# A change to a kernel

A Trainium2 kernel in raw Bass. Each change is traced through the code before it is run; then its result is given, and at the end why.

## The inputs

From the reference program:

~~~python
D_MODEL = 2048
BATCH = 1
SEQ = 256
DEPTH = 1
DEC_BATCH = 8
DEC_SEQ = 8
PAST_LEN = 256
PAGE_SIZE = 128
F32 = jnp.float32
N_META = 16
RMS_EPS = 1e-6
M_H = 4
M_DK = 128
M_DV = 256
M_CHUNK = 64
F_BIAS_INIT = 3.0
A_H = 8
A_DH = 128
IDX_H = 16
IDX_D = 64
TOPK_MAX = 256
Q_BLOCK = 128
REL_BUCKETS = 32
REL_MAX_DIST = 128
PEER_H = 8
PEER_DQ = 256
N_KEYS = 128
N_EXPERTS = N_KEYS * N_KEYS
PEER_TOPK = 16
PEER_BLOCK = 128
IN_SPLITS = (M_H * M_DK, M_H * M_DK, M_H * M_DV, M_H * M_DV, M_H, M_H,
             A_H * A_DH, A_H * A_DH, A_H * A_DH, IDX_H * IDX_D, IDX_D, IDX_H)
P_IN = sum(IN_SPLITS)
MIX = M_H * M_DV + A_H * A_DH
kernel_name = 'mlstm_dsa_peer_hybrid_step'
_drawn_inputs = setup_inputs
def setup_inputs(seed: int = 0) -> dict:
    key = jax.random.key(seed)
    ks = jax.random.split(key, 24)
    n_pages = PAST_LEN // PAGE_SIZE
    n_used = DEC_BATCH * n_pages
    n_pool = n_used + max(1, n_used // 4)
    def nrm(k, shape, s):
        return jax.random.normal(k, shape, F32) * s
    page_table = jax.random.permutation(ks[8], n_pool)[:n_used].reshape(DEC_BATCH, n_pages).astype(jnp.int32)
    return {
        'x_prompt': nrm(ks[0], (BATCH, SEQ, D_MODEL), 1.0),
        'x_sample': nrm(ks[1], (DEC_BATCH, DEC_SEQ, D_MODEL), 1.0),
        'cache_k': nrm(ks[2], (DEPTH, n_pool, PAGE_SIZE, A_H, A_DH), 1.0),
        'cache_v': nrm(ks[3], (DEPTH, n_pool, PAGE_SIZE, A_H, A_DH), 1.0),
        'cache_kidx': nrm(ks[4], (DEPTH, n_pool, PAGE_SIZE, IDX_D), 1.0),
        'state_C': nrm(ks[5], (DEPTH, DEC_BATCH, M_H, M_DK, M_DV), 0.1),
        'state_n': nrm(ks[6], (DEPTH, DEC_BATCH, M_H, M_DK), 0.1),
        'state_m': nrm(ks[7], (DEPTH, DEC_BATCH, M_H), 1.0),
        'page_table': page_table,
        'meta_tokens': nrm(ks[9], (N_META, D_MODEL), 1.0),
        'rel_bias': nrm(ks[10], (REL_BUCKETS, A_H), 0.5),
        'final_norm_g': 1.0 + nrm(ks[11], (D_MODEL,), 0.02),
        'norm1_g': 1.0 + nrm(ks[12], (DEPTH, D_MODEL), 0.02),
        'w_in': nrm(ks[13], (DEPTH, D_MODEL, P_IN), D_MODEL ** -0.5),
        'b_i': nrm(ks[14], (DEPTH, M_H), 0.1),
        'b_f': F_BIAS_INIT + nrm(ks[15], (DEPTH, M_H), 0.1),
        'mh_norm_g': 1.0 + nrm(ks[16], (DEPTH, M_H * M_DV), 0.02),
        'w_out': nrm(ks[17], (DEPTH, MIX, D_MODEL), MIX ** -0.5),
        'norm2_g': 1.0 + nrm(ks[18], (DEPTH, D_MODEL), 0.02),
        'peer_wq': nrm(ks[19], (DEPTH, D_MODEL, PEER_H * PEER_DQ), D_MODEL ** -0.5),
        'peer_k1': nrm(ks[20], (DEPTH, PEER_H, N_KEYS, PEER_DQ // 2), (PEER_DQ // 2) ** -0.5),
        'peer_k2': nrm(ks[21], (DEPTH, PEER_H, N_KEYS, PEER_DQ // 2), (PEER_DQ // 2) ** -0.5),
        'peer_u': nrm(ks[22], (DEPTH, N_EXPERTS, D_MODEL), D_MODEL ** -0.5),
        'peer_v': nrm(ks[23], (DEPTH, N_EXPERTS, D_MODEL), PEER_H ** -0.5),
    }
def setup_inputs(seed=0):
    import zlib
    import numpy as np
    out = dict(_drawn_inputs(seed))
    spreads = {}
    factors = {'final_norm_g': 8.423, 'b_f': 8.0, 'mh_norm_g': 3.107, 'norm2_g': 3.274}
    for name, (base, spread) in spreads.items():
        noise = np.random.default_rng([zlib.crc32(name.encode()), seed]).standard_normal(out[name].shape)
        drawn = base * np.exp(spread * noise) if base else spread * noise
        out[name] = __import__('jax').numpy.asarray(drawn.astype(out[name].dtype))
    for name, factor in factors.items():
        out[name] = (out[name] * factor).astype(out[name].dtype)
    return out
~~~

## The kernel

This version passes the check below. Parts that the changes do not touch are left out, as marked.

~~~python
from contextlib import ExitStack
import numpy as np
import concourse.bass as bass
from concourse import mybir
ALU = mybir.AluOpType
ACT = mybir.ActivationFunctionType
F32 = mybir.dt.float32
I32 = mybir.dt.int32
U32 = mybir.dt.uint32
FR = mybir.dt.float32r
AX_X = mybir.AxisListType.X
P = 128
D = 2048
KC = D // P
META, SEQ, SB, ST = 16, 256, 8, 8
TP = META + SEQ
TS = SB * ST
T = TP + TS
N = SEQ + TS
MH, DK, DV = 4, 128, 256
AH, DH = 8, 128
IH, ID = 16, 64
TOPK_P = 64
PAST, PAGE = 256, 128
TOPK_S = (PAST + ST) // 4
KS = PAST + ST
QW = AH * ST // 2
QG = AH // 2 * (QW + ST)
NK = 128
PH, PK = 8, 16
BUCKETS = 32
EPS = 1e-6
NEG = -1.0e30
GONE = -3.0e38
C_MQ, C_MK, C_MV, C_MO = 0, 512, 1024, 2048
C_IG, C_FG = 3072, 3076
C_AQ, C_AK, C_AV, C_IQ, C_IK, C_IW = 3080, 4104, 5128, 6152, 7176, 7240
J_MQ, J_MK, J_MV, J_MO, J_AQ, J_AK, J_AV, J_IQ = 0, 4, 8, 16, 24, 32, 40, 48
NJ = 56
TILES = NJ + 2
SLOTS = [*range(J_IQ, J_IQ + 8), *range(J_IQ)]
IX_FIRST = 18
NO_META = {*range(J_MQ, J_MQ + 4), *range(J_MO, J_MO + 8), *range(J_AQ, J_AQ + 8), *range(J_IQ, J_IQ + 8)}
NAT = [(0, 128), (128, 128), (256, 16), (TP, TS)]
XTILES = [(0, 128), (128, 128), (256, 80)]
NTILES = [(0, 128), (128, 128), (256, 64)]
BTW = 400
# ... lines 48 to 53 stand in the diff
HSTEPS = 6
POINTS_B = 2 * KC + 3 + 4 + 2 * KC + 1 + 8
LD = 256
SMALL_LOADS = 11
SM_W = (128, 80)
SM = 208
def bucket_of(rel):
    rel = np.maximum(rel, 0)
    half = BUCKETS // 2
    nf = np.maximum(rel, 1).astype(np.float32)
    scale = np.float32(np.log(128 / half))
    large = half + (np.log(nf / np.float32(half)).astype(np.float32) / scale * np.float32(BUCKETS - half)).astype(np.int32)
    return np.where(rel < half, rel, np.minimum(large, BUCKETS - 1))
def constants():
    p = np.arange(P)
    out = {}
    out["ident"] = np.eye(P)
    out["ones"] = np.ones((P, P))
    out["iota"] = np.tile(np.arange(P), (P, 1))
    s = np.arange(TP)
    out["causal_p"] = np.stack([np.where(s[None] <= META + 128 * i + p[:, None], 0, NEG) for i in range(2)], 1).reshape(P, -1)
    t = META + np.arange(SEQ)
    out["decay_p"] = np.stack([np.where(c + p[:, None] <= t[None], 0, NEG) for c, _ in NAT[:3]], 1).reshape(P, -1)
    r = np.arange(TS)
    same = r[:, None] // ST == r[None] // ST
    out["decay_s"] = np.where(same & (r[:, None] <= r[None]), 0, NEG)
    ks = np.arange(KS)
    out["causal_s"] = np.where(ks[None] <= PAST + (r % ST)[:, None], 0, NEG)
    out["head_row"] = (np.arange(MH)[:, None, None] == np.arange(MH)[None, :, None]).repeat(P, 2).reshape(MH, -1)
    out["spread_h"] = np.arange(IH)[:, None] == (p // ST)[None]
    out["same_t"] = (p % ST)[:, None] == np.tile(np.arange(ST), SB)[None]
    ht = np.arange(AH * ST)
    out["pick_b"] = ((r // ST)[:, None, None] == np.arange(SB)[None, :, None]) & ((r % ST)[:, None, None] == (ht % ST)[None, None])
    out["pick_b"] = out["pick_b"].reshape(TS, -1)
    out["flip"] = np.eye(P)[::-1]
    out["flip_t"] = np.kron(np.eye(AH), np.eye(ST)[::-1])
    out["bucket_hot"] = np.arange(BUCKETS)[:, None] == bucket_of(271 - np.arange(RW))[None]
    at, packed, col = {}, [], 0
    for name, a in out.items():
        at[name] = (col, a.shape)
        packed.append(np.pad(a.astype(np.float32), ((0, P - a.shape[0]), (0, 0))))
        col += a.shape[1]
    return at, np.concatenate(packed, 1)
def plan_jobs():
    jobs = []
    for i in range(3):
        jobs += [("x", i, q) for q in range(KC // 4)]
    early = [(key, n % 8) for n, key in enumerate(jobs)] + [(("gcols",), 4), (("bias", 0), 5), (("bias", 1), 6)] + [(("bt", h), 4 + h % 4) for h in range(AH)]
    early += [(("wcol",), 4)] + [(("ix", *divmod(k, IH)), 4 + (k + 1) % 4) for k in range(2 * IH)]
    jobs = [("natki",)]
    jobs += [("nat", i, q) for i in range(4) for q in range(7)]
    jobs += [("cols",), ("n0",), ("bs",)]
    for h in range(MH):
# ... lines 107 to 112 left out
    jobs += [("nout",)]
    for i in range(2):
        jobs += [("wrep",)] if i else []
        for h in range(AH + 3):
            jobs += [("aL", i, h)] if h < AH else []
            jobs += [("sI", h)] if h < SB and i else []
            jobs += [("aP", i, h - 2)] if 2 <= h < AH + 2 else []
            jobs += [("sScore",)] if h == AH and i else []
            jobs += [("aO", i, h - 3)] if h >= 3 else []
    jobs = early + [(key, n % 8) for n, key in enumerate(jobs)]
    lane = 0
    for q in range(SB + 2):
        for key, at_ in (("sL", q), ("sP", q - 1)):
            if 0 <= at_ < SB:
                jobs.append(((key, at_), lane % 6))
                lane += 1
    jobs.append((("sQ",), lane % 6))
    jobs += [(("sO",), 6), (("sT2",), 5)]
    query_jobs = lambda t: [(("qt", t, 0), 0), (("qt", t, 1), 1), (("pS", t, 0), 2), (("qt", t, 2), 3), (("pS", t, 1), 0),
                            (("qt", t, 3), 1), (("pS", t, 2), 2), (("pS", t, 3), 3)]
    pair_jobs = lambda key: [((key, t, 2 * f + d), 2 * (t - 1) + d) for f in range(2) for t in (1, 2) for d in range(2)]
    jobs += [(("wo", 0, d), d) for d in range(4)] + [(("xt", 0, q), 4 + q) for q in range(4)]
    jobs += [(("wq", 0, 0), 0), (("wq", 0, 1), 1), (("qt", 0, 0), 4), (("pS", 0, 0), 6), (("qt", 0, 1), 5), (("wq", 0, 2), 2), (("wq", 0, 3), 3),
             (("pS", 0, 1), 7), (("qt", 0, 2), 0), (("qt", 0, 3), 1), (("pS", 0, 2), 2), (("pS", 0, 3), 3)]
    jobs += pair_jobs("wo") + [(("xt", t, q), q) for t in (1, 2) for q in range(4)]
    jobs += pair_jobs("wq") + query_jobs(1) + query_jobs(2)
    order, home, turn, used = {}, {}, {}, [0] * 8
    for n, (key, b) in enumerate(jobs):
        order[key], home[key], turn[key] = n, b, used[b]
        used[b] += 1
    return order, home, turn
def build(nc, a, o, consts, const_at):
    JOB, HOME, TURN = plan_jobs()
    ctx = ExitStack()
    base = 16512
    def at(name, offset, shape, dt=F32):
        return nc.alloc_sbuf_tensor_at(name, shape, dt, offset=base + offset, align_bytes=4)
    def sem(name):
        return ctx.enter_context(nc.semaphore(name))
    UV_DR = a["peer_uv"]
    ROUNDS = [PH * PK, PH * PK, PH * PK // 2]
    FIRST = [0, PH * PK, 2 * PH * PK]
    TOTAL = sum(ROUNDS)
    COLS = [P, P, TS]
    def tile_of(r):
        t = 0 if r < FIRST[1] else 1 if r < FIRST[2] else 2
        return t, r - FIRST[t]
    def rounds_by(point):
        return min(point, POINTS_B) * 3 // 2 + max(0, point - POINTS_B)
    def full_read(eng, n):
        part, k = n // KC, n % KC
        if k == KC - 1:
# ... lines 165 to 189 stand in the diff
        sp.wait_ge(S["iqz_done"], 1)
        full_rows(a["w_out"][0], 0, range(3))
        xp, xs = a["x_prompt"][0], a["x_sample"].rearrange("b t d -> (b t) d")
        yp, ys = o["y_prompt"][0], o["y_sample"].rearrange("b t d -> (b t) d")
        take(sp, ("sP", SB - 1))
        full_rows(a["w_out"][0], 0, range(3, KC // 2))
        evacuated(sp, ("sT2",))
        sp.dma_start(h1[0][:], xp[0:P]).then_inc(S["xr_in"], 16)
        full_rows(a["w_out"][0], 0, range(KC // 2, KC))
        broadcast(g2, a["norm2_g"][0], "g2_in")
        full_rows(a["peer_wq"][0], 1, range(KC // 2))
        sp.dma_start(kT12[:], a["keys"].rearrange("d (n k) -> d n k", n=2 * PH)).then_inc(S["keys_in"], 16)
        full_rows(a["peer_wq"][0], 1, range(KC // 2, KC))
        take(sp, ("wq", 0, 3))
# ... lines 204 to 212 stand in the diff
        for d in range(4):
            part = slice(512 * d, 512 * d + 512)
            sp.wait_ge(S["y_done"], 3 + d)
            out(ys[:, part], h1[2][0:TS, part])
    def tail_tensor(pe, open_bank, close, flip):
        def add_rows(r):
            t, j = tile_of(r)
            w = COLS[t]
            if j == 0:
                if t == 0:
                    banks_idle(pe, ("pS", 0, 3), range(4, 8))
                elif t == 1:
                    banks_idle(pe, ("pS", 2, 3), range(4))
                elif t == 2:
                    pe.wait_ge(S["y_done"], 1)
                for d in range(4):
                    pe.matmul(accs[t][d][0:w, :], ident[:, 0:w], h1[t][:, 512 * d:512 * d + 512], start=True, stop=False, skip_group_check=True)
            pe.wait_ge(S["diag_done"], r + 1)
            pe.wait_ge(row_in[r % NG], 16 * (r // NG + 1))
            for d in range(4):
                mm = pe.matmul(accs[t][d][0:w, :], diag[r % ND][:, 0:w], rows_in[r % NG][:, D + 512 * d:D + 512 * d + 512],
                               start=False, stop=(j == ROUNDS[t] - 1), skip_group_check=True)
            mm.then_inc(S["acc_done"], 1)
        def sample_turn():
            b = open_bank(("sT2",))
            evacuated(pe, ("sO",))
            for c in range(AH // 2):
                mm = flip(b[:, c * P:(c + 1) * P], outS[:, c * DH:(c + 1) * DH], P)
            close(mm)
        def query(t, q, what):
            b = open_bank((what, t, q))
            evacuated(pe, (("wq" if what == "qt" else "qt"), t, q))
            for n in range(4):
                part = slice((4 * q + n) * P, (4 * q + n + 1) * P)
                if what == "qt":
                    mm = flip(b[:, n * P:(n + 1) * P], qqn[t][:, part], P)
                else:
                    mm = pe.matmul(b[:, n * P:(n + 1) * P], x2T[t][:, 4 * q + n, :], kT12[:, 4 * q + n, :], start=True, stop=True)
            close(mm)
        def first_query(k):
            if k == KC - 4:
                query(0, 0, "qt")
            elif k == KC - 3:
                pe.wait_ge(S["keys_in"], 16)
                query(0, 0, "pS")
            elif k == KC - 2:
                query(0, 1, "qt")
        def product(part, lhs, beside):
            key = ("wo", "wq")[part % 2]
            if part < 2:
                outs = [open_bank((key, 0, d)) for d in range(4)]
                if part == 0:
                    pe.wait_ge(S["lhs_lo"], 1)
                def cell(k, d):
                    n = KC * part + k
                    pe.wait_ge(S["wk_lo"], n + 1)
                    cols = slice(512 * d, 512 * d + 512)
                    pe.matmul(outs[d][:], lh[:, k, :], wfh[n % NH][:, cols], start=(k == 0), stop=False)
                    pe.matmul(outs[d][:], ll[:, k, :], wfh[n % NH][:, cols], start=False, stop=False)
                    mm = pe.matmul(outs[d][:], lh[:, k, :], wfl[n % NF][:, cols], start=False, stop=(k == KC - 1))
                    if k == KC - 1:
                        close(mm)
                    elif d == 3:
                        mm.then_inc(S["wk_used"], 1)
                for k in range(KC - 4):
                    if part and k % 4 == 0:
                        evacuated(pe, ("xt", 0, k // 4))
                    for d in range(4):
                        cell(k, d)
                    if k == 0 and part == 0:
                        sample_turn()
                if part:
                    evacuated(pe, ("xt", 0, 3))
                for d in range(2):
                    for k in range(KC - 4, KC - 1):
                        cell(k, d)
                for d in range(2):
                    cell(KC - 1, d)
                for k in range(KC - 4, KC):
                    for d in (2, 3):
                        cell(k, d)
                    if part and k < KC - 1:
                        beside(k)
                return
# ... lines 297 to 310 stand in the diff
            tiles = ((0,), (1, 2))[g]
            if g:
                pe.wait_ge(S["mix_dup"], 1)
            product(2 * g, (mixB, mix2), beside)
            for _ in range(3):
                beside()
            for t in tiles:
                for q in range(4):
                    b = open_bank(("xt", t, q))
                    pe.wait_ge(S["x2n_done"], 4 * t + q + 1)
                    for n in range(4):
                        mm = flip(b[:, n * P:(n + 1) * P], x2n[t][:, (4 * q + n) * P:(4 * q + n + 1) * P], P)
                    close(mm)
                    if q % 2:
                        beside()
            if g == 0:
                product(1, (), first_query)
                for q, what in ((1, "pS"), (2, "qt"), (3, "qt"), (2, "pS"), (3, "pS")):
                    query(0, q, what)
                return
            evacuated(pe, ("xt", tiles[-1], 3))
            product(2 * g + 1, [x2T[t] for t in tiles], beside)
            beside()
            for t in tiles:
                for q, what in ((0, "qt"), (1, "qt"), (0, "pS"), (2, "qt"), (1, "pS"), (3, "qt"), (2, "pS"), (3, "pS")):
                    query(t, q, what)
                    if what == "pS":
                        beside()
        project(0, lambda: None)
        point, done = [0], [0]
        def beside():
            point[0] += 1
            while done[0] < rounds_by(point[0]) - 1:
                add_rows(done[0])
                done[0] += 1
        project(1, beside)
        while done[0] < TOTAL:
            add_rows(done[0])
            done[0] += 1
    def weight_high(act, n):
# ... lines 351 to 360 stand in the diff
            nc.scalar.activation(gate[t][:, h, :], gate[t][:, h, :], ACT.Exp, accum_out=gsum[t][:, h:h + 1]).then_inc(S["gate_exp"], 1)
        def row_squares(t):
            w = COLS[t]
            act.wait_ge(S["acc_done"], FIRST[t] + ROUNDS[t])
            for d in range(4):
                ins = nc.scalar.activation(h1[t][0:w, 512 * d:512 * d + 512], accs[t][d][0:w, :], ACT.Square, accum_out=ssq[0:w, d:d + 1])
            ins.then_inc(S["sums_sq"], 1)
        def row_root(t):
            w = COLS[t]
            act.wait_ge(S["sums_ms"], t + 1)
            nc.scalar.activation(ssq[0:w, 0:1], ssq[0:w, 0:1], ACT.Sqrt).then_inc(S["sums_rms"], 1)
        def one_gelu(r):
            t, j = tile_of(r)
            act.wait_ge(S["dot_done"], r + 1)
            nc.scalar.activation(dots[t % 2][:, j:j + 1], dots[t % 2][:, j:j + 1], ACT.Gelu).then_inc(S["gelu_done"], 1)
            if t and j == 0:
                row_squares(t - 1)
            if t and j == 1:
                row_root(t - 1)
        def evacuate(key, dst):
            b = take(act, key)
            give(nc.scalar.copy(dst, b[:] if len(dst.shape) == 2 else b[:].rearrange("p (n w) -> p n w", n=4)), key)
        def project(g, beside):
            tiles = ((0,), (1, 2))[g]
            def squares_of(t, d):
                evacuated(act, ("wo", t, d))
                part = slice(512 * d, 512 * d + 512)
                return nc.scalar.activation(x2n[t][:, part], h1[t][:, part], ACT.Square, accum_out=nst[t][:, d:d + 1])
            if g == 0:
                for n in range(3, KC):
                    weight_high(act, n)
                nc.scalar.activation(nst[0][:, 6:7], ident[:, 0:1], ACT.Sqrt)
                for d in range(2):
                    squares_of(0, d)
                for n in range(KC, KC + 2):
                    weight_high(act, n)
                for d in range(2, 4):
                    ins = squares_of(0, d)
                ins.then_inc(S["norm_sq"], 1)
            else:
                for f in range(2):
                    for _ in range(KC):
                        beside()
                    for t in tiles:
                        for d in range(2):
                            ins = squares_of(t, 2 * f + d)
                ins.then_inc(S["norm_sq"], 1)
            beside()
            act.wait_ge(S["norm_ms"], g + 1)
            for t in tiles:
                ins = nc.scalar.activation(nst[t][:, 4:5], nst[t][:, 4:5], ACT.Sqrt)
            ins.then_inc(S["norm_rms"], 1)
            beside()
            beside()
            for t in tiles:
                for q in range(4):
                    if g:
                        evacuate(("xt", t, q), x2T[t][:, 4 * q:4 * q + 4, :])
                    else:
                        b = take(act, ("xt", 0, q))
                        nc.scalar.copy(lh[:, 4 * q:4 * q + 4, :], b[:].rearrange("p (n w) -> p n w", n=4)).then_inc(S["lhs_hi"], 1)
                    if q % 2:
                        beside()
            if g == 0:
                for n in range(KC + 2, 2 * KC):
                    weight_high(act, n)
                for q, what in ((0, "wq"), (1, "wq"), (0, "qt"), (0, "pS"), (1, "qt"), (2, "wq"), (3, "wq"),
                                (1, "pS"), (2, "qt"), (3, "qt"), (2, "pS"), (3, "pS")):
                    if what == "wq":
                        evacuate((what, 0, q), qqn[0][:, 512 * q:512 * q + 512])
                    else:
                        evacuate((what, 0, q), (x2T if what == "qt" else sc)[0][:, 4 * q:4 * q + 4, :])
                return
            else:
                for f in range(2):
                    for _ in range(KC):
                        beside()
                    if f == 0:
                        act.wait_ge(S["e_done"], PH)
                    for t in tiles:
                        for d in range(2 * f, 2 * f + 2):
                            evacuate(("wq", t, d), qqn[t][:, 512 * d:512 * d + 512])
            beside()
            for t in tiles:
                for q, what in ((0, "qt"), (1, "qt"), (0, "pS"), (2, "qt"), (1, "pS"), (3, "qt"), (2, "pS"), (3, "pS")):
                    evacuate((what, t, q), (x2T if what == "qt" else sc)[t][:, 4 * q:4 * q + 4, :])
                    if what == "pS":
                        beside()
        project(0, lambda: None)
        exp_gate(0, 0)
        point, done = [0], [0]
        gate_at = {HSTEPS * h - 1: (0, h) for h in range(1, PH)}
        for t in (1, 2):
            gate_at.update({POINTS_B + HSTEPS * (PH * (t - 1) + h) + 5: (t, h) for h in range(PH)})
        def beside():
            point[0] += 1
            while done[0] < min(rounds_by(point[0]), TOTAL):
                one_gelu(done[0])
                done[0] += 1
# ... lines 460 to 467 left out
    def tail_pool(pool):
        take(pool, ("wq", 0, 3))
# ... lines 470 to 481 left out
    def tail_vector(dve, link):
# ... lines 483 to 495 left out
        def head_step(t, h, u):
# ... lines 497 to 501 left out
            elif u == 2:
# ... lines 503 to 505 left out
            elif u == 3:
                next_pair(sums, pair, cand[:])
                nc.vector.tensor_tensor(gate[t][:, h, :], sums[:], sums[:, 0:1].to_broadcast([P, PK]), ALU.subtract).then_inc(S["best_done"], 1)
# ... lines 509 to 511 left out
            elif u == 4:
# ... lines 513 to 535 left out
        def row_mean(t):
# ... lines 537 to 539 left out
            nc.vector.tensor_scalar(ssq[0:w, 0:1], yst[0:w, 0:1], 1.0 / D, EPS, ALU.mult, ALU.add).then_inc(S["sums_ms"], 1)
        def row_out(t):
# ... lines 542 to 544 left out
            dve.wait_ge(S["gf_in"], 16)
            for d in range(4):
                part = slice(512 * d, 512 * d + 512)
                ins = nc.vector.scalar_tensor_tensor(h1[t][0:w, part], accs[t][d][0:w, :], yst[0:w, 1:2], gf[0:w, part], ALU.mult, ALU.mult)
                if t == 2 or d == 3:
                    ins.then_inc(S["y_done"], 1)
        def one_dot(r):
            t, j = tile_of(r)
            dve.wait_ge(row_in[r % NG], 16 * (r // NG + 1))
            u = rows_in[r % NG][:, 0:D]
# ... lines 555 to 561 left out
        def project(g, beside):
            tiles = ((0,), (1, 2))[g]
            def add_input(t, d):
                part = slice(512 * d, 512 * d + 512)
                b = take(dve, ("wo", t, d))
                give(nc.vector.tensor_tensor(h1[t][:, part], h1[t][:, part], b[:], ALU.add), ("wo", t, d))
# ... lines 568 to 588 left out
            for t in tiles:
                link(nc.vector.tensor_reduce(nst[t][:, 5:6], nst[t][:, 0:4], AX_X, ALU.add))
                ins = nc.vector.tensor_scalar(nst[t][:, 4:5], nst[t][:, 5:6], 1.0 / D, EPS, ALU.mult, ALU.add)
# ... lines 592 to 595 left out
            for t in tiles:
                link(nc.vector.reciprocal(nst[t][:, 5:6], nst[t][:, 4:5]))
                for q in range(4):
                    part = slice(512 * q, 512 * q + 512)
                    nc.vector.scalar_tensor_tensor(x2n[t][:, part], h1[t][:, part], nst[t][:, 5:6], g2[:, part], ALU.mult, ALU.mult).then_inc(S["x2n_done"], 1)
            if g == 0:
                for q in range(4):
                    b = take(dve, ("xt", 0, q))
                    dve.wait_ge(S["lhs_hi"], q + 2)
                    give(nc.vector.tensor_tensor(ll[:, 4 * q:4 * q + 4, :], b[:].rearrange("p (n w) -> p n w", n=4),
                                                 lh[:, 4 * q:4 * q + 4, :].bitcast(F32), ALU.subtract), ("xt", 0, q))
# ... lines 607 to 624 left out
        def beside():
            point[0] += 1
            last = min(rounds_by(point[0]), TOTAL)
            step = True
            while done[0] < last or step:
                r, done[0] = done[0], min(done[0] + 1, last)
                if r < last:
                    one_dot(r)
                if done[0] == last:
# ... lines 634 to 636 left out
                if r < last:
# ... lines 638 to 650 left out
    with ctx:
# ... lines 652 to 657 left out
        PR = 29696
        CH = T * 4
        projT = at("projT", PR, [P, NJ, T])
        xnat = at("xnat", PR, [P, 3, D])
        WR = PR + NJ * CH
        wring = [at(f"wring{s}", WR + s * 16384, [P, KC, LD]) for s in range(2)]
        mixA, mixB = [at(f"mix{n}", WR + 33024 + 8192 * n, [P, KC, P]) for n in range(2)]
        mixC = at("mixC", WR + 33024 + 16384, [P, KC, TS])
        mix = (mixA, mixB, mixC)
        NR = WR + 33024 + KC * CH
        mv_nat = at("mv_nat", NR, [P, 4, MH, DV + 1])
        av_nat = at("av_nat", NR + 16448, [P, 4, AH * DH])
        mk_nat = at("mk_nat", WR + 16448, [P, 4, MH * DK])
        g1 = at("g1", 8192, [P, D])
        squares = at("squares", 16384, [P, D])
        grow = at("grow", 6016, [56, P])
        xnh = at("xnh", NR + 512, [P, KC, T], FR)
        xnl = at("xnl", WR + 33024, [P, KC, T], FR)
        wh = [at(f"wh{s}", NR + 22016 + 8192 * s, [P, KC, P], FR) for s in range(2)]
        wl = [at(f"wl{s}", WR + s * 16384, [P, KC, LD], FR) for s in range(2)]
# ... lines 678 to 682 left out
        C0 = [at(f"C0_{s}", WR + s * 8224, [P, SB, DV + 1]) for s in range(2)]
# ... lines 684 to 700 left out
        cc = WR + 31232
# ... lines 702 to 712 left out
        pages = at("pages", small + 40, [1, SB * 2], I32)
        nrow = at("nrow", small + 104, [SB * MH, P])
        relb = at("relb", small + 616, [BUCKETS, AH])
        npr = at("npr", small + 648, [P, MH])
        nsa = at("nsa", small + 664, [P, SB * MH])
        nout = at("nout", WR + 33024 + 20480, [SB * MH, P])
        ML = PR + J_MV * CH
        decay = at("decay", ML, [P, 3, SEQ])
        gated = at("gated", ML + 3072, [P, 3, SEQ])
        hnorm = [at(f"hnorm{s}", ML + 6144 + 1024 * s, [P, DV]) for s in range(2)]
        kw = at("kw", ML + 8192, [P, 3, DK])
        cout = at("cout", ML + 9728, [P, DV])
        AV = PR + J_AV * CH
        qz = at("qz", AV, [P, SB, TS // 2 + ST])
        kwz = at("kwz", AV + 2304, [TS, SB, DK])
        relu = [at(f"relu{s}", AV + 6400 + s * 1088, [P, TP]) for s in range(3)]
        hnormS = at("hnormS", AV + 6400, [TS, DV])
        decayS = at("decayS", WR + 54016, [TS, TS])
        gatedS = at("gatedS", WR + 54272, [TS, TS])
        TS0 = NR + 32832
        sqS = at("sqS", TS0 + 3296, [TS, DV])
        stM = at("stM", TS0 + 4320, [TS, 3])
        MX = WR + 33024
        natk = [at(f"natk{s}", MX + s * 2048, [P, 512]) for s in range(2)]
        nki = at("nki", MX + 8320, [P, 4, ID])
        bt = at("bt", 8192, [P, AH, BTW])
        logit = [at(f"logit{s}", PR + 1088 * s, [P, TP]) for s in range(3)]
        probT = [at(f"probT{s}", PR + 3264 + s * 1536, [P, 3, P]) for s in range(2)]
        SI = PR + 16384
        iqz = at("iqz", WR + 24640, [P, SB, P])
        kiT = at("kiT", SI + 4096, [P, SB, KS])
        reluS = at("reluS", WR, [P, SB, KS])
        wz = at("wz", TS0, [P, SB * (TS + ST)])
        kT = [at(f"kT{s}", o_, [P, AH, KS]) for s, o_ in enumerate((NR, 113408))]
        pz = at("pz", 92672, [P, 2, AH, 2 * TS - ST])
        vpage = [at(f"vpage{s}", o_, [P, 2, AH * DH]) for s, o_ in enumerate((PR, PR + 8192, SI))]
        pzn = at("pzn", NR + 38400, [TS, AH, TS])
        newS = at("newS", NR + 40448, [AH * ST, TS])
        same8 = at("same8", NR + 40704, [TS, SB])
        qpad = at("qpad", 100352, [P, NQ, 2 * QG])
        scoreS = at("scoreS", 134752, [TS, KS])
        keepS = at("keepS", TS0 + 4352, [TS, KS])
        biasS = at("biasS", 133696, [AH * ST, KS])
        top8S = at("top8S", TS0 + 5408, [TS, 8])
        logitS = [at(f"logitS{s}", AV + 2304 + s * 1056, [AH * ST, KS]) for s in range(2)]
        stS = at("stS", AV + 4416, [AH * ST, 4])
        outS = at("outS", 8192, [P, AH * DH // 2])
        h1 = [at(f"h1_{n}", 8192 + 8192 * n, [P, D]) for n in range(3)]
        rows_in = [at(f"rows_in{n}", 32768 + 16384 * n, [P, 2 * D]) for n in range(NG)]
        diag = [at(f"diag{n}", 98304 + 512 * n, [P, P]) for n in range(ND)]
        wk = [at(f"wk{n}", 100352 + 4096 * n, [P, HD]) for n in range(NW)]
        full_at = [100352 + 8192 * n for n in range(3)] + [62464 + 8192 * n for n in range(3)]
# ... lines 765 to 770 stand in the diff
        sums = at("sums", TK, [P, PK])
        pair = at("pair", TK + 64, [P, PK], U32)
        best = at("best", TK + 128, [P, 2, PK])
        besti = at("besti", TK + 256, [P, 2, PK], U32)
        bestf = at("bestf", TK + 384, [P, 2, PK])
        place = at("place", TK + 512, [P, 2, PK], U32)
        placef = at("placef", TK + 640, [P, 2, PK])
        slot = at("slot", TK + 768, [P, 2, PK])
        cand = at("cand", TK + 896, [P, PK * PK])
        equal = at("equal", TK + 1920, [P, PK, PK])
        gsum = [at(f"gsum{n}", TK + 2944 + 32 * n, [P, PH]) for n in range(3)]
        ssq = at("ssq", TK + 3040, [P, 4])
        yst = at("yst", TK + 3056, [P, 4])
        nst = [at(f"nst{n}", TK + 3072 + 32 * n, [P, 8]) for n in range(3)]
        ident2 = at("ident2", TK + 3168, [P, TS])
        gf = at("gf", WR + 33024, [P, D])
        mix2 = at("mix2", 128512, [P, KC, P])
        x2n = [at(f"x2n{n}", 154368 + 8192 * n, [P, D]) for n in range(3)]
        x2T = [at(f"x2T{n}", o_, [P, KC, P]) for n, o_ in enumerate((178944, WR + 33024 + 8192, 128512))]
        qqn = [at(f"qqn{n}", o_, [P, D]) for n, o_ in enumerate((187136, 178944, 187136))]
        sc = [at(f"sc{n}", o_, [P, 2 * PH, NK]) for n, o_ in enumerate((187136, 178944, 187136))]
        kT12 = at("kT12", 195328, [P, 2 * PH, NK])
        g2 = at("g2", 203520, [P, D])
        expert = [at(f"expert{n}", 2048 + 512 * n, [P, PH * PK], I32) for n in range(3)]
        gate = [at(f"gate{n}", 3584 + 512 * n, [P, PH, PK]) for n in range(3)]
        dots = [at(f"dots{n}", 5120 + 512 * n, [P, PH * PK]) for n in range(2)]
        expert2 = at("expert2", small, [P, PH * PK // 2], I32)
        gate2 = at("gate2", small + 256, [P, PH * PK // 2])
        bank = [ctx.enter_context(nc.psum_tensor(f"bank{i}", [P, 512], F32)) for i in range(8)]
        accs = [bank[4:8], bank[0:4], bank[4:8]]
        rb_dram = nc.dram_tensor("rb_dram", (AH, RW), F32).ap()
        bank_free = [sem(f"bank_free{i}") for i in range(8)]
        mm_ready = sem("mm_ready")
        S = {n: sem(n) for n in (
            "const_in", "ki_sent", "v_sent", "m_sent", "nsa_done", "small_in", "x_in0", "x_in1", "x_in2", "g1_in", "mean_done", "rms_done",
            "gate_rows", "bhot_in", "bt_in", "act_step", "vec_step", "square", "square_used",
            "rnorm_sqrt", "rnorm_done", "xn_done", "xnh_done", "xnl_done", "w_hi", "w_lo", "w_in0", "w_in1",
            "proj_mm", "proj_lo", "proj_hi", "gates", "gates_ln", "rows_done", "rows_exp", "ones_set",
            "decay_done", "kw_done", "hn", "ssq", "rms", "cout_sent", "c_in0", "c_in1", "c_sent0", "c_sent1",
            "qz_zero", "kwz_done", "natk_sent0", "natk_sent1", "out_sent", "row_sent", "relu_used", "logit_done",
            "exp_done", "prob_done", "iqz_zero", "iqz_done", "ki_in", "iqz_half", "sO_done", "pz_zero", "knew_done", "wz_done", "keepS_done",
            "qpad_zero", "qpad_done", "k_in0", "k_in1", "v_in0", "v_in1", "v_in2", "logitS_done", "expS_done", "probS_done",
            "best_done", "gate_exp", "e_done", "wk_used", "wk_hi", "wk_lo", "lhs_hi", "lhs_lo", "xr_in", "g2_in", "keys_in", "norm_sq", "norm_ms", "norm_rms",
            "x2n_done", "mix_dup", "c_rows",
            "dot_done", "gelu_done", "diag_done", "acc_done", "sums_sq", "sums_ms", "sums_rms", "y_done", "gf_in",
        )}
        row_in = [sem(f"row_in{n}") for n in range(NG)]
        wk_in = [sem(f"wk_in{n}") for n in range(NW)]
        wf_in = [sem(f"wf_in{n}") for n in range(NF)]
        def take(eng, key):
            eng.wait_ge(mm_ready, JOB[key] + 1)
            return bank[HOME[key]]
        def give(ins, key):
# ... lines 824 to 826 left out
        def banks_idle(eng, key, which=range(8)):
# ... lines 828 to 843 left out
        def _(sp):
# ... lines 845 to 862 left out
            sp.dma_start(g1[:], bass.AP(tensor=g.tensor, offset=g.offset, ap=[[0, P], [1, D]])).then_inc(S["g1_in"], 16)
# ... lines 864 to 868 left out
            for r, g in ((0, a["norm1_g"][0]), (16, a["norm2_g"][0]), (32, a["final_norm_g"])):
# ... lines 870 to 907 left out
            for i, (_, w_) in enumerate(NAT):
                sp.dma_start(rows_out("kidx", i), nki[0:w_, i, :]).then_inc(S["ki_sent"], 16)
            for i, (_, w_) in enumerate(NAT):
# ... lines 911 to 973 left out
        def _(pe):
# ... lines 975 to 1004 left out
            for i, (_, w) in enumerate(XTILES):
# ... lines 1006 to 1040 left out
            for i, (c, w) in enumerate(NAT):
                mm = flip(b[0:w, ID * i:ID * i + ID], ikT[0:ID, c:c + w], ID)
            close(mm)
            for i, (c, w) in enumerate(NAT):
                for q, j in enumerate((J_MV, J_MV + 4, J_AV, J_AV + 4, J_AK, J_AK + 4, J_MK)):
# ... lines 1046 to 1052 left out
            for j, (c, w) in enumerate(NAT):
                mm = flip(b[0:w, MH * j:MH * j + MH], crow[:, c:c + w], MH)
            for j, (c, w) in enumerate(NTILES):
# ... lines 1056 to 1199 left out
        def _(act):
# ... lines 1201 to 1211 left out
            def token_high(i):
                c, w = XTILES[i]
                for q in range(4):
                    b = take(act, ("x", i, q))
                    nc.scalar.copy(xnh[:, 4 * q:4 * q + 4, c:c + w], b[:, 0:4 * w].rearrange("p (n w) -> p n w", n=4)).then_inc(S["xnh_done"], 1)
            def high(n):
# ... lines 1218 to 1222 left out
                nc.scalar.copy(wh[n % 2][:, :, 0:w], wring[b % 2][:, :, P * (n % 2):P * (n % 2) + w]).then_inc(S["w_hi"], 1)
            def tile_out(n):
                act.wait_ge(S["proj_mm"], n + 1)
                t0 = tile_tokens(n)
                if n == 0:
                    ins = nc.scalar.copy(ikT[:], bank[0][:, 0:T])
                elif n == 1:
                    ins = nc.scalar.mul(iwT[:], bank[1][64:64 + IH, 0:T], scale_i)
                else:
                    ins = nc.scalar.copy(projT[:, SLOTS[n - 2], t0:T], bank[n % 4][:, t0:T])
# ... lines 1233 to 1247 left out
            for n in range(TILES + 2):
# ... lines 1249 to 1259 left out
                elif n == 9:
# ... lines 1261 to 1263 left out
                elif n == 38:
                    name, count = evacuated_by(2 + SLOTS.index(J_MO + 7))
# ... lines 1266 to 1268 left out
            for i, (_, w) in enumerate(NAT):
                ins = nc.scalar.copy(nki[0:w, i, :], b[0:w, ID * i:ID * i + ID])
            give(ins, ("natki",))
            for i, (_, w) in enumerate(NAT):
                for q in (2, 3, 4, 5):
# ... lines 1274 to 1277 left out
                    give(nc.scalar.copy(dst, b[0:w, :]), ("nat", i, q))
            for h in range(MH):
                evacuated(act, ("mR", h))
                for j in range(3):
                    part = decay[0:NAT[j][1], j, SINCE[j]:SEQ]
                    ins = nc.scalar.activation(part, part, ACT.Exp)
# ... lines 1284 to 1298 left out
            for i in range(2):
                for h in range(AH + 3):
# ... lines 1301 to 1311 left out
                    if 2 <= h < AH + 2:
                        k = i * AH + h - 2
                        b = take(act, ("aP", i, h - 2))
                        nc.scalar.copy(probT[k % 2][:, 0:1 + i, :], b[:, 0:(1 + i) * P].rearrange("p (n w) -> p n w", n=1 + i))
                        give(nc.scalar.copy(probT[k % 2][0:META, 1 + i, :], b[0:META, (1 + i) * P:(2 + i) * P]), ("aP", i, h - 2))
                    if h >= 3:
                        b = take(act, ("aO", i, h - 3))
                        give(nc.scalar.copy(mix[i][:, AH + h - 3, :], b[:, 0:P]), ("aO", i, h - 3))
            act.wait_ge(S["pz_zero"], 1)
            act.wait_ge(S["m_sent"], 32)
            nc.scalar.copy(lh[:], mixA[:]).then_inc(S["lhs_hi"], 1)
            for q in range(SB + 1):
# ... lines 1324 to 1327 left out
                if q:
# ... lines 1329 to 1332 left out
                    give(nc.scalar.copy(pz[:, 0:2, :, TS - ST:TS], b[:, 0:2 * AH * ST].rearrange("p (n h t) -> p n h t", n=2, h=AH)), ("sP", n))
# ... lines 1334 to 1336 left out
            give(nc.scalar.copy(outS[:], b[:]), ("sO",))
            weight_high(act, 2)
            b = take(act, ("sT2",))
            give(nc.scalar.copy(mixC[:, AH:2 * AH, :], b[:].rearrange("p (h t) -> p h t", h=AH)), ("sT2",))
# ... lines 1341 to 1386 left out
        def _(dve):
# ... lines 1388 to 1392 left out
            def row_scale(i):
# ... lines 1394 to 1396 left out
                nc.vector.tensor_scalar(r, r, 1.0 / D, EPS, ALU.mult, ALU.add).then_inc(S["mean_done"], 1)
# ... lines 1398 to 1401 left out
            def token_low(i):
                c, w = XTILES[i]
                for q in range(4):
                    b = take(dve, ("x", i, q))
                    dve.wait_ge(S["xnh_done"], 4 * i + q + 1)
                    give(nc.vector.tensor_tensor(xnl[:, 4 * q:4 * q + 4, c:c + w], b[:, 0:4 * w].rearrange("p (n w) -> p n w", n=4),
                                                 xnh[:, 4 * q:4 * q + 4, c:c + w].bitcast(F32), ALU.subtract), ("x", i, q))
            def low(n):
                w = tile_width(n)
                dve.wait_ge(S["w_hi"], n + 1)
                part = slice(P * (n % 2), P * (n % 2) + w)
                ring = n // 2 % 2
                nc.vector.tensor_tensor(wl[ring][:, :, part], wring[ring][:, :, part], wh[n % 2][:, :, 0:w].bitcast(F32), ALU.subtract).then_inc(S["w_lo"], 1)
# ... lines 1415 to 1431 left out
            def gate_rows():
                link(nc.vector.tensor_tensor(rrow[:], bcum[:], mrow[:], ALU.subtract))
                nc.vector.tensor_tensor(crow[:], li[:], bcum[:], ALU.subtract)
# ... lines 1435 to 1462 left out
            for n in range(TILES + 2):
# ... lines 1464 to 1473 left out
                elif n == 3:
                    gate_inputs()
                elif n == 5:
                    dve.wait_ge(S["gates_ln"], 1)
                    link(nc.vector.scalar_tensor_tensor(lf[:], mrow[:], 0.0, tmp[:], ALU.min, ALU.subtract))
                    link(nc.vector.memset(tmp[:], 0.0))
                    scans([(0, TP, 0.0)])
                elif n == 6:
                    scans([(TP + ST * q, ST, m0[:, q:q + 1]) for q in range(SB)])
                elif n == 7:
                    gate_rows()
                elif 10 <= n < 10 + AH:
                    b = take(dve, ("bt", n - 10))
                    give(nc.vector.tensor_copy(bt[:, n - 10, :], b[:, 0:BTW]), ("bt", n - 10))
                elif 48 <= n < 56:
# ... lines 1489 to 1492 left out
                elif n == IX_FIRST:
# ... lines 1494 to 1503 left out
            for i, (_, w) in enumerate(NAT):
# ... lines 1505 to 1510 left out
            for j, (_, w) in enumerate(NAT):
                nc.vector.tensor_copy(ccol[0:w, j, :], b[0:w, MH * j:MH * j + MH])
            for j, (_, w) in enumerate(NTILES):
# ... lines 1514 to 1637 left out
            for q in range(SB + 1):
                if q == 2:
                    dve.wait_ge(S["lhs_hi"], 1)
                    nc.vector.tensor_tensor(ll[:], mixA[:], lh[:].bitcast(F32), ALU.subtract).then_inc(S["lhs_lo"], 1)
# ... lines 1642 to 1663 left out
INS = ["x_prompt", "x_sample", "cache_k", "cache_v", "cache_kidx", "state_C", "state_n", "state_m", "page_table",
       "meta_tokens", "rel_bias", "final_norm_g", "norm1_g", "w_in", "b_i", "b_f", "mh_norm_g", "w_out", "norm2_g",
       "peer_wq", "peer_k1", "peer_k2", "peer_u", "peer_v"]
OUTS = [("y_prompt", (1, SEQ, D)), ("y_sample", (SB, ST, D)),
# ... lines 1668 to 1671 left out
def kernel(**inputs):
# ... lines 1673 to 1676 left out
    for name in INS:
        arrays[f"in_{name}"] = np.ascontiguousarray(inputs[name])
        if name in ("cache_k", "cache_kidx", "peer_k1", "peer_k2", "peer_u", "peer_v"):
            continue
# ... lines 1681 to 1685 left out
    small = np.zeros((D, SM), w.dtype)
# ... lines 1687 to 1708 left out
~~~

## The check

Each version is built for the chip and then run in the instruction-level simulator with its race detector on. The run must end, and the outputs must be finite and agree with the reference within bounds. A version can fail by a data race, a semaphore race, a deadlock, NaN or inf, wrong values, a read of memory that it has not written, or a refusal by the build. The simulator fills memory that was never written with NaN and refuses most reads of bytes that still belong to an earlier tile.

## Change 1, to the kernel above

~~~diff
--- before.py
+++ after.py
@@ -48,6 +48,8 @@
 RW = 528
 NG, ND, NW, NF, NH = 4, 4, 6, 6, 4
 NQ = 3
+HELD = (KC - 2, KC - 1)
+RING = KC - len(HELD)
 SEEN = (META + P, TP)
 SINCE = (0, 112, 240)
 HD = 1024
@@ -165,25 +167,31 @@
             take(eng, (("wo", "wq")[part], 0, 3))
         else:
             eng.wait_ge(S["wk_used"], (KC - 1) * part + k + 1)
+    def raw_row(n):
+        return held[HELD.index(n)] if n in HELD else wf[n % NF]
+    def ring_row(part, f, k):
+        return RING * f + k if part == 2 else 2 * RING + KC * f + k
     def tail_sync(sp, out):
         def full_rows(w, part, rows_=range(KC)):
             for k in rows_:
                 n = KC * part + k
                 if n >= NF:
                     full_read(sp, n - NF)
-                sp.dma_start(wf[n % NF][:], w[P * k:P * k + P, :]).then_inc(wf_in[n % NF], 16)
+                sp.dma_start(raw_row(n)[:], w[P * k:P * k + P, :]).then_inc(wf_in[n % NF], 16)
         def weight_rows(w, part):
-            for row in range(2 * KC):
-                r = 2 * KC * (part - 2) + row
-                k, f = row % KC, row // KC
+            for f, k in ((f, k) for f in range(2) for k in range(KC)):
+                if part == 2 and k in HELD:
+                    continue
+                r = ring_row(part, f, k)
+                last = r - NW - 2 * RING
                 if r < NW:
                     full_read(sp, 2 * KC - 1)
+                elif last < 0:
+                    sp.wait_ge(S["wk_used"], 2 * (KC - 1) + r - NW + 1)
+                elif last % KC == KC - 1:
+                    take(sp, ("wq", 2, 2 * (last // KC) + 1))
                 else:
-                    last = r - NW
-                    if last % KC == KC - 1:
-                        take(sp, (("wo", "wq")[last // (2 * KC)], 2, 2 * (last // KC % 2) + 1))
-                    else:
-                        sp.wait_ge(S["wk_used"], 2 * (KC - 1) + last - last // KC + 1)
+                    sp.wait_ge(S["wk_used"], 2 * (KC - 1) + 2 * RING + last - last // KC + 1)
                 sp.dma_start(wk[r % NW][:], w[P * k:P * k + P, HD * f:HD * f + HD]).then_inc(wk_in[r % NW], 16)
         def broadcast(dst, src, done):
             sp.dma_start(dst[:], bass.AP(tensor=src.tensor, offset=src.offset, ap=[[0, P], [1, D]])).then_inc(S[done], 16)
@@ -204,9 +212,9 @@
         sp.dma_start(h1[1][:], xp[P:2 * P]).then_inc(S["xr_in"], 16)
         for n in range(2):
             sp.dma_start(h1[2][TS * n:TS * n + TS, :], xs).then_inc(S["xr_in"], 16)
-        broadcast(gf, a["final_norm_g"], "gf_in")
         weight_rows(a["w_out"][0], 2)
         weight_rows(a["peer_wq"][0], 3)
+        broadcast(gf, a["final_norm_g"], "gf_in")
         for t in range(2):
             sp.wait_ge(S["y_done"], t + 1)
             out(yp[P * t:P * t + P], h1[t][:])
@@ -297,14 +305,19 @@
             for f in range(2):
                 outs = [[open_bank((key, t, 2 * f + d)) for d in range(2)] for t in (1, 2)]
                 for k in range(KC):
-                    r = 2 * KC * (part - 2) + KC * f + k
-                    pe.wait_ge(wk_in[r % NW], 16 * (r // NW + 1))
+                    kept = part == 2 and k in HELD
+                    if kept:
+                        weights = [held[HELD.index(k)][:, HD * f + 512 * d:HD * f + 512 * d + 512] for d in range(2)]
+                    else:
+                        r = ring_row(part, f, k)
+                        pe.wait_ge(wk_in[r % NW], 16 * (r // NW + 1))
+                        weights = [wk[r % NW][:, 512 * d:512 * d + 512] for d in range(2)]
                     for n in range(2):
                         for d in range(2):
-                            mm = pe.matmul(outs[n][d][:], lhs[n][:, k, :], wk[r % NW][:, 512 * d:512 * d + 512], start=(k == 0), stop=(k == KC - 1))
+                            mm = pe.matmul(outs[n][d][:], lhs[n][:, k, :], weights[d], start=(k == 0), stop=(k == KC - 1))
                             if k == KC - 1:
                                 close(mm)
-                    if k < KC - 1:
+                    if k < KC - 1 and not kept:
                         mm.then_inc(S["wk_used"], 1)
                     beside()
         def project(g, beside):
@@ -351,10 +364,10 @@
         act.wait_ge(wf_in[n % NF], 16 * (n // NF + 1))
         if n >= NH:
             full_read(act, n - NH)
-        nc.scalar.copy(wfh[n % NH][:], wf[n % NF][:]).then_inc(S["wk_hi"], 1)
+        nc.scalar.copy(wfh[n % NH][:], raw_row(n)[:]).then_inc(S["wk_hi"], 1)
     def weight_low(dve, n):
         dve.wait_ge(S["wk_hi"], n + 1)
-        nc.vector.tensor_tensor(wfl[n % NF][:], wf[n % NF][:], wfh[n % NH][:].bitcast(F32), ALU.subtract).then_inc(S["wk_lo"], 1)
+        nc.vector.tensor_tensor(wfl[n % NF][:], raw_row(n)[:], wfh[n % NH][:].bitcast(F32), ALU.subtract).then_inc(S["wk_lo"], 1)
     def tail_scalar(act, link):
         def exp_gate(t, h):
             act.wait_ge(S["best_done"], PH * t + h + 1)
@@ -765,6 +778,7 @@
         wf = [at(f"wf{n}", o_, [P, D]) for n, o_ in enumerate(full_at)]
         wfl = [at(f"wfl{n}", o_, [P, D], FR) for n, o_ in enumerate(full_at)]
         wfh = [at(f"wfh{n}", o_, [P, D], FR) for n, o_ in enumerate((46080, 54272, 29696, 37888))]
+        held = [at(f"held{n}", o_, [P, D]) for n, o_ in enumerate((WR + 33024, 162560))]
         lh = at("lh", 16640, [P, KC, P], FR)
         ll = at("ll", 176384, [P, KC, P], FR)
         TK = 124928
~~~

### Trace

1. The hunks in order.
 - Constants: `HELD = (14, 15)`, `RING = 14`.
 - `raw_row` and `ring_row` are added. `full_rows` loads `w_out` rows 14 and 15 into `held[0]`/`held[1]` on the same `wf_in` slots. `weight_rows` skips those rows for part 2 and has new `wk_used` values.
 - `broadcast(gf, ...)` moves after both `weight_rows` calls.
 - `product`, part 2: the weights of k = 14, 15 come from `held`, with no `wk_in` wait and no `wk_used` increment.
 - `weight_high`/`weight_low` read `raw_row(n)`.
 - `held` is allocated at `WR + 33024` and 162560, 8192 bytes each.

2. Addresses. T = 336, so CH = 1344 and WR = 29696 + 56·1344 = 104960. `held[0]` is 137984..146176, the same bytes as `mixA` and `gf`. `held[1]` is 162560..170752. NR = 137984 + 21504 = 159488, so `kT[0]` is 159488..167936 and `mv_nat` 159488..175936. `x2n[1]` is 154368 + 8192 = 162560, 8192 bytes: exactly `held[1]`.

3. Does loading row 14 overwrite `mixA` while it is being read? Before n = 14 the queue runs `full_read(sp, 8)`, a wait for `wk_used` >= 9. PE raises `wk_used` only after `pe.wait_ge(S["lhs_lo"], 1)`, and `lhs_lo` comes from the VectorE subtract reading `mixA` and `lh`. That subtract waited for `lhs_hi`, which the ScalarE copy of `mixA` increments. Both reads precede the DMA.

4. Does loading row 15 overwrite `kT[0]` or `mv_nat`? It waits for `wk_used` >= 10. PE raises that in `project(0)`, with the `sL` jobs planned ahead of the `wo` jobs. The Trainium skill's TensorE page says matmuls start and complete in program order, so earlier PE reads are over. The sample loops of PE are left out, so other users of these bytes there are not visible.

5. Split of rows 14 and 15. n = 14 uses slot 2 and n = 15 slot 3 of `wf_in`, as before, so `16 * (n // NF + 1)` stays 48 for both. `wfl[2]` is no longer the raw source, but its old reader, row 8, is done: `full_read(sp, 8)` precedes the DMA, ScalarE waits for `wf_in`, VectorE for `wk_hi`. PE waits `wk_lo` >= 16 in part 0, so its later reads of `held` follow both DMAs. Both buffers are written under their own names before being read.

6. Ring counts. Part 2 has `ring_row` 0..27, part 3 has 28..59.
 - r = 0..5: `full_read(sp, 31)` takes `("wq", 0, 3)`.
 - r = 6: last = −28, wait 30 + 1 = 31, the first part-2 increment.
 - r = 33: last = −1, wait 30 + 28 = 58. Part 2 increments for k = 0..13 in both f, 28 in all, so this frees row 27.
 - r = 34: last = 0, wait 59, the first increment of part 3.
 - r = 49: last = 15, `take(("wq", 2, 1))`.
 - r = 59: last = 25, wait 30 + 28 + 25 − 1 + 1 = 83, the 25th increment of part 3, which row 25 gives since k = 15 of f = 0 has none.
 The PE waits use the same r, so counts match and no stall arises.

7. `gf` over `held[0]`: is it loaded while PE still reads row 14? The broadcast is behind the wait for 83, past all of part 2. Its reader `row_out` has `dve.wait_ge(S["gf_in"], 16)`. Accumulation of t = 0 needs 128 rounds and `rounds_by(80)` is 120, so it finishes after the projections; the late load blocks nothing the weight rows need.

8. New operands: `held` slices are [P, 512] fp32 in SBUF, the same dtype and shape as the `wk` slices. That is a legal moving operand.

9. `held[1]` against `x2n[1]`: who writes `x2n[1]` first? Not the final `scalar_tensor_tensor` but ScalarE, in `squares_of`: `nc.scalar.activation(x2n[t][:, part], h1[t][:, part], ACT.Square, ...)`. In g = 1 it is called after 16 `beside()` in each f, for t = 1, 2 and d = 0, 1. So at f = 0 `squares_of(1, 0)` writes `x2n[1][:, 0:512]`, while part 2 is still running.

10. Do columns save it? At f = 0 PE reads `held[1][:, 0:1024]` for k = 15, and the f = 0 squares of t = 1 write columns 0..1023. The f = 1 columns 1024..2047 are untouched by these, so values for f = 1 survive. The remaining question is the f = 0 reads of k = 15 themselves.

11. PE order at f = 0, k = 15: (n=0,d=0), (n=0,d=1), (n=1,d=0), (n=1,d=1). Each closes its bank. `close` of the first satisfies `take(dve, ("wo", 1, 0))`, because the job order is (1,0), (1,1), (2,0), (2,1). VectorE adds and `give`s bank 0. `squares_of(1, 0)` has only `evacuated(act, ("wo", 1, 0))` and then writes columns 0..511 of `held[1]`. The third matmul, for t = 2, d = 0, reads `held[1][:, 0:512]`. Its own close is awaited only for `("wo", 2, 0)`, later in ScalarE's loop.

12. Does another wait order them? ScalarE's 16 points need gelus up to r = 23, whose dot waits for `row_in` of slot 3. Reusing that slot concerns r = 19. PE, after 15 points, has added r <= 20 (`rounds_by(15) - 1` = 21), before k = 15 starts. So the rounds do not force ScalarE behind the k = 15 matmuls. VectorE lines 568-588 are left out, but the printed `add_input` gives bank 0 as soon as its own add is done, and ScalarE waits for that bank alone. PE order covers only PE instructions.

13. The pattern repeats: `squares_of(1, 1)` writes columns 512..1023, which (n=1,d=1) reads; at f = 1 `squares_of(1, 2)` and `(1, 3)` overlap the t = 2 reads of columns 1024..2047. In the old code these matmuls read `wk`, at 100352..124928, away from `x2n[1]`.

14. Weighing. Counts, the `gf` move and the loads close. The fault left is ScalarE's write of `x2n[1]` against PE's t = 2 reads of `held[1]`, with no semaphore between them. In time the matmul may well read first, so values could come out right, but the order is not enforced and the race detector should report it. The forecast is a data race in SBUF, first met at the end of f = 0 of part 2.

Verdict before the run: it fails with a data race (chance of passing: 6 in 100).

### Result

The version failed with a data race.

~~~text
RaceCondition: Single-core race (core 0)
WRITE(x2n1_213) without proper synchronization with prior op READ(held1_188) which is PE instruction #4093, but this WRITE is only synchronized with PE instructions through #4091.
Prior Instruction I-5830 :  PE Matmult out=[dt.float32@bank2_set:[[512, 128], [1, 512]]] in=[dt.float32@held1_188_set:[[2048, 128], [1, 512]], dt.float32@mix2_211_set+1920:[[2048, 128], [1, 128]]] start_tensor_calc=False stop_tensor_calc=True tile_size=(128, 128) tile_position=(0, 0)  update:S[mm_ready]++1
Current Instruction I-8856 : ACT Activation wait:S[bank_free0]>=32 out=[dt.float32@x2n1_213_set:[[2048, 128], [1, 512]], dt.float32@nst1_207_set:[[8, 128], [1, 1]]] in=[dt.float32@h1_1_155_set:[[2048, 128], [1, 512]], 0, 1, 0] func=ActivationFunctionType.Square 
~~~

## Trying a fix

Step 11 found this: the ScalarE write to `x2n1` (I-8856) waits only for `bank_free0` and is ordered through PE #4091, while #4093 reads the same columns of `held1`. ScalarE must wait for the last close of each half; step 13's pairs need it too.

~~~diff
--- before.py
+++ after.py
@@ -415,4 +415,5 @@
                     for _ in range(KC):
                         beside()
+                    take(act, ("wo", 2, 2 * f + 1))
                     for t in tiles:
                         for d in range(2):
~~~

The added wait counts the close of `("wo", 2, 2 * f + 1)`, the last matmul of each half to read `held[1]`, so the squares follow those reads in both halves. The squares of f = 0 stay in columns 0 to 1023, away from the reads of f = 1. The same loop already waited for that bank's evacuation, so no new cycle should arise. A later fault around `gf` could still show, but its wait for 83 looks sufficient. Chance of passing: 88 in 100.

The patched version passed the check.

The clean run confirms the forecast; the patched version was not run on a chip. The patch cures the fault in both halves and keeps the whole change. It adds slightly more order than needed: `squares_of(1, 2 * f)` needs only the close of `("wo", 2, 2 * f)`, whose matmul reads its columns, while `squares_of(1, 2 * f + 1)` needs the last close. The printed code shows no other place to mend.

## Why change 1 failed

The deciding rule comes from the Trainium skill's architecture overview: engines run in parallel, and only a semaphore orders them. A bank given back vouches for the matmuls up to the one that closed it, not for later ones that read the same weights.

Before the change, part 2 took its weights only from `wk`, and its other operands, `mixB` and `mix2`, also lie outside `x2n[1]`. A chip could feed squares into the t = 2 product (chip effect not run).

The trace in hindsight. The forecast was right and by the true cause: step 2 found the shared bytes, step 9 the early write, step 11 the missing order. Steps 6 and 7 hold on a recount: 83 as the last ring wait and 120 rounds by point 80. So does step 12's comparison of gelu up to r = 23 with PE rounds up to 20.

Step 12's reading of when the bank is released has left-out VectorE lines beside it; the message settles that doubt. Step 4's doubt about other users of those bytes is settled only in the simulator, since the patched version passed. Step 13's further pairs follow from the printed columns though the message names one pair; the same added line covers them.

To carry over. When weights are parked in a buffer that a later tile reuses, check that each write of that tile waits for the last matmul that reads the bytes it overwrites, across all output tiles, not merely for the matmul whose bank was just evacuated.
